# A change to a kernel

A Trainium2 kernel in raw Bass. Each change is traced through the code before it is run; then its result is given, and at the end why.

## The inputs

From the reference program:

~~~python
D_MODEL = 1024
BATCH = 1
SEQ = 256
DEPTH = 2
H_A = 8
DH_A = 128
D_CQ = 256
ROT_A = DH_A // 4
H_IDX = 8
D_IDX = 64
ROT_IDX = D_IDX // 4
TOPK_MAX = 256
Q_BLOCK = 128
ROPE_THETA = 500000.0
MAX_POS_OFFSET = 1024
N_R = 64
H_R = D_MODEL // N_R
D_R = H_R * N_R
LORA_W = 64
LORA_A = 64
LORA_V = 32
LORA_G = 128
GN_EPS = 64e-5
D_FF = ((8 * D_MODEL // 3 + 127) // 128) * 128
CONV_W = 3
LN_EPS = 1e-5
ATT_SIZES = (D_CQ, DH_A, DH_A, D_IDX, H_IDX)
RWKV_SIZES = (D_R, D_R, D_R, LORA_W, LORA_A, LORA_G)
N_ATT = sum(ATT_SIZES)
N_GATE = 2 * D_MODEL
N_RWKV = sum(RWKV_SIZES)
N_IN0 = N_ATT + N_GATE + N_RWKV
N_IN = N_IN0 + LORA_V
kernel_name = 'hybrid_dsa_rwkv7_deepnorm_trunk'
~~~

The reference program's inputs, by name, type and shape:

~~~text
x: float32 [1, 256, 1024]
positions: int32 [1, 256]
w_in0: float32 [1024, 5960]
w_in_rest: float32 [1, 1024, 5992]
b_gate: float32 [2, 2048]
g_cq: float32 [2, 256]
w_uq: float32 [2, 256, 1024]
w_iq: float32 [2, 256, 512]
g_ik: float32 [2, 64]
b_ik: float32 [2, 64]
w_oa: float32 [2, 1024, 1024]
mu_rwkv: float32 [2, 3328]
mu_vres: float32 [1, 32]
w0: float32 [2, 1024]
w2: float32 [2, 64, 1024]
a0: float32 [2, 1024]
a2: float32 [2, 64, 1024]
v0: float32 [1, 1024]
v2: float32 [1, 32, 1024]
g2: float32 [2, 128, 1024]
k_k: float32 [2, 1024]
k_a: float32 [2, 1024]
r_k: float32 [2, 16, 64]
g_lnx: float32 [2, 1024]
b_lnx: float32 [2, 1024]
w_ob: float32 [2, 1024, 1024]
w_out: float32 [2, 1024, 1024]
ln1_g: float32 [2, 1024]
ln1_b: float32 [2, 1024]
w_up: float32 [2, 1024, 5632]
conv_w: float32 [2, 3, 2816]
conv_b: float32 [2, 2816]
w_down: float32 [2, 2816, 1024]
ln2_g: float32 [2, 1024]
ln2_b: float32 [2, 1024]
~~~

## The kernel

This version passes the check below. Parts that the changes do not touch are left out, as marked.

~~~python
import math
from contextlib import ExitStack
import numpy as np
import concourse.bass as bass
from concourse import mybir
F32 = mybir.dt.float32
F32R = mybir.dt.float32r
I32 = mybir.dt.int32
U32 = mybir.dt.uint32
ALU = mybir.AluOpType
ACT = mybir.ActivationFunctionType
AX = mybir.AxisListType.X
P = 128
D = 1024
T = 256
# ... lines 16 to 19 left out
H_A, DH_A, D_CQ, ROT_A = 8, 128, 256, 32
H_IDX, D_IDX, ROT_IDX = 8, 64, 16
# ... lines 22 to 33 left out
NFR = ROT_A // 2 + ROT_IDX // 2
DECAY = math.exp(-0.5)
CH = 64
NCH = T // CH
# ... lines 38 to 63 left out
    return [("gate", i) for i in range(start, start + GATES_CHUNKS[g])]
def pairs_done(g, lev=None, c=None):
    ends = [(p, gap_of(g, 4 * i + 3)) for i, p in enumerate(round_pairs(g))]
    if c is None:
        return [p for p, n in ends if n < 14 and -(-(n - 3) // 2) == lev]
    return [p for p, n in ends if n >= 14 and (n - 14) // 3 == c]
def gate_slots(pairs):
    return [("gate", 2 * i + b) for i in pairs for b in range(2)]
def stream_order(layer):
    s = [("att", i) for i in range(5)]
    s += [("lora", 0), ("lora", 1)] + rkv_slots(0)[:2]
    s += [n for n in scores_order(layer) if isinstance(n, tuple)]
    s += gate_slots(range(GATES_FIRST))
    for g in range(GROUPS):
        if g + 1 < GROUPS:
            s += rkv_slots(g + 1)
        s += gate_slots([i for kind, i in gates_of(g)])
    s += [("oa", i) for i in range(KB)] + [("ob", i) for i in range(KB)] + [("out", i) for i in range(KB)]
    for i in range(FB):
        s += [("up", i), ("up", FB + i)]
    s += [("down", i) for i in range(FB)]
    return s
def scores_order(layer):
    k0, k1, v0, v1 = rkv_slots(0)[2:]
    fill = [("vres", 0)] * (layer > 0) + [k0, k1, v0]
    s = [fill[0], ("iq", 0), fill[1], "qiT", fill[2], "s0", "s1"] + fill[3:] + ([] if layer else [("uq", 0)])
    s += ["s2", "s3", ("uq", 0) if layer else ("uq", 1), "s4", "s5"] + [("uq", 1)] * layer + [v1]
    return s
def rkv_slots(g):
    return [("rkv", 8 * t + GB * g + b) for t in (RKV_ORDER if g else range(3)) for b in range(GB)]
SLOTS = [(l, *s) for l in range(DEPTH) for s in stream_order(l)]
SLOT_AT = {s: n for n, s in enumerate(SLOTS)}
SPLIT = ("oa", "ob", "out", "up", "down")
SPLITS = [s for s in SLOTS if s[1] in SPLIT and not (s[1] == "oa" and s[2] < 2 * OA_EARLY)]
SPLIT_AT = {s: m for m, s in enumerate(SPLITS)}
NS = 4
MIDS = [s for s in SLOTS if s[1] == "gate" and s[2] >= 2 * GATES_FIRST or s[1] == "rkv" and s[2] % KB >= GB
        or s[1] == "oa" and s[2] < 2 * OA_EARLY or s[1] == "lora" or s[1] == "rkv" and s[2] % KB < GB]
MID_AT = {s: m for m, s in enumerate(MIDS)}
NM = 2
MID_PER_LAYER = len(MIDS) // DEPTH
CPAR = [("b_gate", 16), ("mu", 27), ("w0", 8), ("a0", 8), ("v0", 8), ("k_k", 8), ("k_a", 8), ("r_k", 8),
        ("g_lnx", 8), ("b_lnx", 8), ("ln1_b", 8), ("ln2_b", 8), ("g_cq", 2), ("conv_w", 3 * FB), ("conv_b", FB)]
CPAR_AT = {n: sum(w for _, w in CPAR[:i]) for i, (n, _) in enumerate(CPAR)}
NCPAR = sum(w for _, w in CPAR)
DPAR = [("omu", 27), ("hw0", 8), ("ha0", 8), ("hv0", 8), ("hgate", 16), ("hka", 8), ("omhka", 8)]
# ... lines 110 to 116 stand in the diff
class Steps:
    def __init__(self, sem, names):
        self.sem, self.names, self.value, self.next = sem, names, {}, 0
        for r, steps in enumerate(names):
            for name in steps:
                self.value[r, name] = len(self.value) + 1
    def __call__(self, r, name):
        return self.sem, self.value[r, name]
    def inc(self, r, name):
        self.next += 1
        assert self.value[r, name] == self.next, (r, name, self.value[r, name], self.next)
        return self.sem, 1
def trunk(nc, x_in, pos_in, stream, lora_in, cpar_in, rpar_in, const_in, masks_in, out, x_dram, v_dram):
    ctx = ExitStack()
    with ctx:
        def sb(name, shape, dt=F32):
            return ctx.enter_context(nc.sbuf_tensor(name, shape, dt))
        rounded = {}
        def sb_or_parts(name, shape):
            with nc.sbuf_tensor(f"{name}_r", shape, F32R) as t:
                pass
            rounded[name] = t
            return sb(name, shape)
        def sem(name):
            return ctx.enter_context(nc.semaphore(name))
        ps = ctx.enter_context(nc.psum_tensor("ps", [P, 8, 512], F32))
        def bank(n):
            return ps[:, n, :]
        def units(n):
            return ps[:, n:n + 2, :].rearrange("p k (u s) -> p (k u) s", s=P)
        def unit64(n):
            return ps[:, n, :].rearrange("p (u s) -> p u s", s=CH)
        def half64(what, k):
            a = 4 * CH * ("W", "XW").index(what)
            return ps[:, 2 + k, a:a + 4 * CH].rearrange("p (u s) -> p u s", s=CH)
        def step64(n):
            return ps[:, n, 0:GB * CH].rearrange("p (b s) -> p b s", s=CH)
        def tok(n):
            return ps[:, n, :].rearrange("p (b t) -> p b t", t=T)
        ring = sb_or_parts("ring", [P, RING, D])
        x_tok = sb_or_parts("x_tok", [P, TT, D])
        xT = sb_or_parts("xT", [P, KB, T])
        gates = sb_or_parts("gates", [P, 2 * KB, T])
        yb = sb_or_parts("yb", [P, KB, T])
        oT = sb_or_parts("oT", [P, H_A, T])
# ... lines 162 to 168 left out
        const = sb_or_parts("const", [P, NCONST])
        masks = sb("masks", [P, 2, LEVELS, CH], U32)
        half = sb("half", [P, 16])
        p_tok = sb("p_tok", [P, TT, N_ATT])
        kid = sb("kid", [P, TT, 2, D_IDX])
        kirow = sb("kirow", [P, 2 * D_IDX])
        cqT = sb("cqT", [P, 2, T])
        kT = sb("kT", [P, T])
        kiT = sb("kiT", [P, 2, T])
        keep = sb("keep", [P, TT, T])
        small = sb("small", [P, 64])
        scratch = sb("scratch", [P, 1536])
        rel = scratch[:, 0:1024].rearrange("p (a n) -> p a n", a=2)
        qi_tok = rel
        lg = scratch[:, 0:768]
        pT = scratch[:, 768:1536].rearrange("p (a n) -> p a n", a=2)
        sines = sb("sines", [P, 2, TT, NFR])
        ang = sb("ang", [P, 3, TT, NFR])
        pos = sb("pos", [P, TT], I32)
        posf = sb("posf", [P, TT])
        ln = sb("ln", [P, TT, 24])
        rs_ks, vs_dC = sb_or_parts("rs_ks", [P, 2, GB, T]), sb_or_parts("vs_dC", [P, 2, GB, T])
        tha_kkn, X_Y = sb_or_parts("tha_kkn", [P, 2, GB, T]), sb_or_parts("X_Y", [P, 2, NU, CH])
        rs, ks = rs_ks[:, 0, :, :], rs_ks[:, 1, :, :]
        vs_own, dC = vs_dC[:, 0, :, :], vs_dC[:, 1, :, :]
        tha, kkn = tha_kkn[:, 0, :, :], tha_kkn[:, 1, :, :]
        dA, dB, tmp = sb("dA", [P, GB, T]), sb("dB", [P, GB, T]), sb("tmp", [P, GB, T])
        gT = sb("gT", [P, GB, T])
        arcs = [sb_or_parts(f"arc{i}", [P, NU, 2, CH]) for i in range(2)]
        arc = arcs[0]
        qiT = arc[:, :, :, :].rearrange("p (h a) b s -> p h (a b s)", h=4)
        vtmp = scratch[:, 1024:1536]
        b_k = sb_or_parts("b_k", [P, 2, NU, CH])
        nT_rb, ak_rk = sb_or_parts("nT_rb", [P, NU, 2, CH]), sb_or_parts("ak_rk", [P, NU, 2, CH])
        W_bt, kt_V = sb("W_bt", [P, 2, NU, CH]), sb("kt_V", [P, 2, NU, CH])
        b_of, k_of = b_k[:, 0, :, :], b_k[:, 1, :, :]
        nT, rb = nT_rb[:, :, 0, :], nT_rb[:, :, 1, :]
        ak, rk = ak_rk[:, :, 0, :], ak_rk[:, :, 1, :]
        W, bt = W_bt[:, 0, :, :], W_bt[:, 1, :, :]
        kt, Vc = kt_V[:, 0, :, :], kt_V[:, 1, :, :]
        X, Y = X_Y[:, 0, :, :], X_Y[:, 1, :, :]
        for name in ("o_hi0", "o_hi1", "yb_hi0", "yb_hi1", "w_hi2", "w_lo2"):
            rounded[name] = sb(name, [P, 4, T], F32R)
        sq = sb("sq", [P, NU, CH])
        akV = sq
        Zs, Qs, S = sb("Zs", [P, GB, CH]), sb("Qs", [P, GB, CH]), sb("S", [P, 2, GB, CH])
        Sa = sb("Sa", [P, GB, CH])
        diag = [t[:, :, :].rearrange("p a b -> p (a b)") for t in (Zs, Qs)]
        ktV = sb("ktV", [P, (NCH - 1) * GB, CH])
        pend = sb("pend", [P, 2, GB, NCH])
# ... lines 219 to 226 stand in the diff
        def words(name):
            t = rounded[name]
            if len(t.shape) == 3:
                return t[:, :, :].rearrange("p a b -> p (a b)")
            return t[:, :, :, :].rearrange("p a b c -> p (a b c)")
        def f32(parts):
            return parts.bitcast(F32)
        w_hi = [words(t) for t in ("tha_kkn", "b_k", "w_hi2", "arc0")]
        w_lo = [words(t) for t in ("rs_ks", "vs_dC", "w_lo2", "X_Y")]
        o_hi = [words(t) for t in ("o_hi0", "o_hi1")]
        yb_hi = [words(t) for t in ("yb_hi0", "yb_hi1")]
        mix_hi = [rounded["gates"][:, KB + i, :] for i in range(KB)]
        mix_lo = [rounded["gates"][:, i, :] for i in range(KB)]
        xT_hi, xT_lo = rounded["xT"], rounded["oT"]
        xr_hi = rounded["x_tok"][:, :, :].rearrange("p a b -> p (a b)")
        xr_lo = [rounded[f"yb_hi{j}"] for j in range(2)]
        hid_hi = [words(t)[:, T * i:T * i + T] for t in ("yb_hi0", "yb_hi1", "o_hi0", "o_hi1", "nT_rb", "ak_rk") for i in range(4)]
        hid_lo = ([rounded["gates"][:, i, :] for i in range(2 * KB)] + [rounded["yb"][:, i, :] for i in range(KB)])
        def block_of(t, i):
            return t[i // 4][:, T * (i % 4):T * (i % 4) + T]
        def blocks(t, i, n):
            return t[:, i:i + n, :].rearrange("p a b -> p (a b)")
        YB_RUNS = [[(0, 4), (4, 2)], [(6, 2)]]
        def yb_hi_run(i, n):
            return yb_hi[i // 4][:, T * (i % 4):T * (i % 4 + n)]
        conv = [dA, dB]
        def flat(t):
            return t[:, :, :].rearrange("p a b -> p (a b)")
        thv = W.rearrange("p (b c) s -> p b (c s)", b=GB)
        def by_unit(t):
# ... lines 257 to 263 stand in the diff
        def dp(name, i=0, n=1):
            a = DPAR_AT[name] + i
            return dpar[:, a:a + n]
        def q64(h):
            return slice(64 * h, 64 * h + 64)
        HEADS = (q64(0), q64(1))
        OTHER = (q64(1), q64(0))
        R = DEPTH * GROUPS
        L2 = range(DEPTH)
        lv = range(1, LEVELS)
        landed = [sem(f"slot{i}_landed") for i in range(RING)]
        slot_used = sem("slot_used")
        x_in_sbuf = [sem(f"x_half{t}_in_sbuf") for t in range(TT)]
        inputs_in = sem("inputs_in")
        lora_landed = sem("lora_landed")
        rows_landed = sem("rows_landed")
        stored = sem("stored")
        x_saved = sem("x_saved")
        x_back = sem("x_back")
        v_saved = sem("v_saved")
        v_back = sem("v_back")
        zeroed = sem("zeroed")
        tables_dve = sem("tables_dve")
        kid_half = sem("kid_half")
        rowsel_rounded = sem("rowsel_rounded")
        tables = sem("tables")
        def used(l, kind, i):
            return slot_used, SLOT_AT[l, kind, i] + 1
        def pair_slots(n):
            kind, i = n
            return {"lora": [("lora", 0), ("lora", 1)], "vres": [("vres", 0)],
                    "rkv": [("rkv", 8 * (i % 3) + GB * (i // 3) + b) for b in range(GB)],
                    "gate": [("gate", 2 * i), ("gate", 2 * i + 1)],
                    "oa": [("oa", 2 * i), ("oa", 2 * i + 1)], "ob": [("ob", 2 * i), ("ob", 2 * i + 1)],
                    "up": [("up", i), ("up", FB + i)]}[kind]
        pairs = []
        for l in L2:
            seen = []
            for s in stream_order(l):
                kind, i = s
                n = {"lora": ("lora", 0), "vres": ("vres", 0), "rkv": ("rkv", i % 8 // 2 * 3 + i // 8),
                     "gate": ("gate", i // 2), "oa": ("oa", i // 2), "ob": ("ob", i // 2),
                     "up": ("up", i % FB)}.get(kind)
                if n and n not in seen:
                    seen.append(n)
            pairs += [(l, n) for n in seen]
# ... lines 310 to 363 left out
        dve_att = Steps(sem("dve_att"), [["wi", "kst", "kmv"] + rope("rk") + ["cq", "kic", "ki"] + rope("rki") + rope("rqi")
# ... lines 365 to 367 left out
                                         + sum([[f"causal{t}"] + sum([[f"max{t}{i}", f"rep{t}{i}"] for i in range(8)], [])
# ... lines 369 to 372 left out
        pe_prep = Steps(sem("pe_prep"), [(["ss", "zw", "za"] if r % GROUPS else ["zw", "za", "ss"]) + (["zv"] if r >= GROUPS else []) + ["rnT", "rnx"]
# ... lines 374 to 376 left out
        dve_prep = Steps(sem("dve_prep"), [(["ss"] if r % GROUPS else []) + ["s", "cum", "cp"]
                                           + (["rnTh", "rnT", "pend"] if r % GROUPS else ["pend", "ss", "rnTh", "rnT"]) + [ "kkn", "k2", "kb", "arc", "bneg", "kp"]
# ... lines 379 to 402 left out
        def _(sp):
# ... lines 404 to 408 left out
            sp.dma_start(const[:, P:NCONST], const_in[:, P:NCONST]).then_inc(inputs_in, 16)
# ... lines 410 to 510 left out
        def _(pe):
# ... lines 512 to 515 left out
            def pair_pieces(l, n, rhs):
                d = pair_at[l, n]
                dst = tok(d % 2)
                def piece(b, name, k0):
                    if b == 0 and k0 == 0 and d >= 2:
                        pe.wait_ge(*pair_free(*pairs[d - 2]))
                    if (l, *name) in MID_AT:
                        m = MID_AT[l, *name] % MID_PER_LAYER
                        pe.wait_ge(*dve_mid(l, m))
                        hi, lo = mid_hi[m % NM], rounded["ring"][:, SLOT_AT[l, *name] % RING, :]
# ... lines 526 to 540 left out
            def o_parts(kb):
                return block_of(o_hi, kb), rounded["oT"][:, kb, :]
# ... lines 543 to 554 left out
            def split_blocks(l, n, rhs):
                d = pair_at[l, n]
                def block(b, name):
# ... lines 558 to 560 left out
                    for kb in range(KB):
# ... lines 562 to 564 left out
                        mm = product(tok(d % 2)[:, b, :], [x[:, kb * P:kb * P + P] for x in w], parts,
# ... lines 566 to 568 left out
            def turned_half(l, w, t):
# ... lines 570 to 576 left out
                for i in range(4):
                    for b in range(2):
                        dst = tok(banks[i])[:, b, t * P:t * P + P]
# ... lines 580 to 584 left out
                    if w == "T":
                        mm.then_inc(*pe_x.inc(l, f"T{t}{i}"))
                    elif t:
                        mm.then_inc(*pe_x.inc(l, f"U{i}"))
            def prep_1(r):
                l, g = divmod(r, GROUPS)
                if g == 0:
                    pe.wait_ge(*act_lora(l, "tanh"))
                    pe.wait_ge(lora_landed, 32 * (l + 1))
                    pe.wait_ge(*act_att(l, "qT"))
                else:
                    pe.wait_ge(*act_att(l, f"o{g - 1}"))
                for b in range(GB):
                    c = (GB * g + b) * P
                    zw = pe.matmul(tok(6)[:, b, :], lora_w[0:64, 0, c:c + P], lora[0:64, 0, :], start=True, stop=True)
                    if b == GB - 1:
                        zw.then_inc(*pe_prep.inc(r, "zw"))
                    za = pe.matmul(tok(7)[:, b, :], lora_w[64:128, 0, c:c + P], lora[64:128, 0, :], start=True, stop=True)
                za.then_inc(*pe_prep.inc(r, "za"))
            def prep_v(r):
                l, g = divmod(r, GROUPS)
                if l:
                    pe.wait_ge(*dve_par(l, "lsig"))
                    pe.wait_ge(*act_prep(r, "thw"))
                    for b in range(GB):
                        c = (GB * g + b) * P
                        mm = pe.matmul(tok(6)[:, b, :], lora_w[:, 2, c:c + P], lora[:, 2, :], start=True, stop=True)
                    mm.then_inc(*pe_prep.inc(r, "zv"))
            def prep_ss(r):
                l, g = divmod(r, GROUPS)
                if g == 0:
                    pe.wait_ge(*act_att(l, "qT"))
                else:
                    pe.wait_ge(*act_wkv(r - 1, "ktV"))
                pe.wait_ge(*act_prep(r, "kk2"))
                for b in range(GB):
                    for t in range(TT):
                        j = 2 * (GB * t + b)
                        mm = pe.matmul(bank(4)[:, j:j + 2], tmp[:, b, t * P:t * P + P], C["hsel"], start=True, stop=True)
                mm.then_inc(*pe_prep.inc(r, "ss"))
            def prep_rnT(r):
                pe.wait_ge(*pool_prep(r, "rn"))
                for t in range(TT):
                    mm = pe.transpose(bank(4)[0:4, P + t * P:2 * P + t * P], rn[:, 4 * t:4 * t + 4], ident)
                mm.then_inc(*pe_prep.inc(r, "rnT"))
# ... lines 630 to 638 stand in the diff
                if (r + 1) % GROUPS:
                    pe.wait_ge(*dve_att(r // GROUPS, f"lh{(r + 1) % GROUPS}"))
                else:
                    pe.wait_ge(*act_att(r // GROUPS, f"o{GROUPS - 1}"))
                mm = turned(unit64(6), yt)
                mm.then_inc(*pe_yT.inc(r, "yT"))
            def bonus(r):
                l, g = divmod(r, GROUPS)
                pe.wait_ge(*dve_prep(r, "rkk"))
                pe.wait_ge(*(act_y(r - 1, "yn") if g else dve_att(l, f"lg{g}")))
                pe.matmul(bank(6), C["bones"], flat(tmp), start=True, stop=True).then_inc(*pe_bonus.inc(r, "bonus"))
                for b in range(GB):
                    c = (GB * g + b) * P
                    mm = pe.matmul(tok(7)[:, b, :], lora_w[:, 1, c:c + P], lora[:, 1, :], start=True, stop=True)
                mm.then_inc(*pe_bonus.inc(r, "zg"))
            def att_logits(l, g):
                r = GROUPS * l + g
                pe.wait_ge(*act_wkv(r, "tokB"))
                for h in range(2):
                    pe.matmul(bank(6)[:, h * T:h * T + T], qT[:, 2 * g + h, P:T], kT[:, :], start=True, stop=True)
                for h in range(2):
                    mm = pe.matmul(bank(7)[:, h * P:h * P + P], qT[:, 2 * g + h, 0:P], kT[:, 0:P], start=True, stop=True)
                mm.then_inc(*pe_att.inc(l, f"lg{g}"))
            def att_probs(l, g):
                pe.wait_ge(*dve_att(l, f"pn{g}"))
                pe.wait_ge(*dve_bv(GROUPS * l + g, "bv"))
                pe.wait_ge(*act_g(GROUPS * l + g, "g"))
                for h in range(2):
                    b = bank(6 + h)
                    pe.transpose(b[:, 0:P], lg[:, 512 + h * P:512 + h * P + P], ident)
                    for s in range(2):
                        mm = pe.transpose(b[:, P + s * P:2 * P + s * P], lg[:, h * T + s * P:h * T + s * P + P], ident)
                mm.then_inc(*pe_att.inc(l, f"pT{g}"))
            def att_values(l, g):
                pe.wait_ge(*act_att(l, f"pT{g}"))
                v0, v1 = p_tok[:, 0, C_V:C_V + DH_A], p_tok[:, 1, C_V:C_V + DH_A]
                for h in range(2):
                    o = tok(6)[:, h, :]
                    pe.matmul(o[:, 0:P], v0, pT[:, h, 0:P], start=True, stop=True)
                    pe.matmul(o[:, P:T], v0, pT[:, h, P:2 * P], start=True, stop=False)
                    mm = pe.matmul(o[:, P:T], v1, pT[:, h, 2 * P:3 * P], start=False, stop=True)
                mm.then_inc(*pe_att.inc(l, f"o{g}"))
            def per_head(dst, left, right, u, start=True, stop=True):
                for q in HEADS:
                    mm = pe.matmul(dst[q], left[q, u, :], right[q], start=start, stop=stop)
# ... lines 684 to 816 left out
            for l in L2:
# ... lines 818 to 843 left out
                for kb in range(2):
                    for t in range(TT):
                        mm = pe.transpose(tok(6)[:, kb, t * P:t * P + P], p_tok[:, t, kb * P:kb * P + P], ident)
# ... lines 847 to 854 left out
                def vres():
# ... lines 856 to 858 left out
                    for kb in range(KB):
                        mm = pe.matmul(tok(d % 2)[:, 0, :], w[:, kb * P:kb * P + P], xT[:, kb, :],
# ... lines 861 to 879 left out
                def index_turned():
                    pe.wait_ge(*dve_att(l, "rqi"))
                    for i in range(4):
                        for t in range(TT):
                            mm = pe.transpose(tok(2 + i // 2)[:, i % 2, t * P:t * P + P], qi_tok[:, t, i * P:i * P + P], ident)
# ... lines 885 to 913 left out
                for h in range(H_A):
                    for t in range(TT):
                        mm = pe.transpose(tok(4 + h // 2)[:, h % 2, t * P:t * P + P],
# ... lines 917 to 948 left out
                def yb_parts(kb):
                    if kb in (0, 6):
                        pe.wait_ge(*dve_parts(l, f"yb{kb // 6}"))
                    return block_of(yb_hi, kb), rounded["yb"][:, kb, :]
# ... lines 953 to 987 left out
        def _(act):
            def shift_scaled(l, n, dst, blocks):
                act.wait_ge(*pair_done(l, n))
                src = tok(pair_at[l, n] % 2)
# ... lines 992 to 1012 left out
            def gate(l, i):
                act.wait_ge(*pair_done(l, ("gate", i)))
                src = tok(pair_at[l, ("gate", i)] % 2)
# ... lines 1016 to 1019 left out
            def xT_out(l):
                banks = x_banks(l, "T")
                for t in range(TT):
                    for i in (0, 2) if t else range(4):
                        act.wait_ge(*pe_x(l, f"T{t}{i}"))
                        dst, src = xT[:, 2 * i:2 * i + 2, t * P:t * P + P], tok(banks[i])[:, :, t * P:t * P + P]
# ... lines 1026 to 1032 left out
            def xU_out(l):
                for i in range(4):
                    act.wait_ge(*pe_x(l, f"U{i}"))
                    for b in range(2):
                        last = act.activation(xT_hi[:, 2 * i + b, :], tok(x_banks(l, "U")[i])[:, b, :], ACT.Identity,
# ... lines 1038 to 1057 left out
            def prep_tanh(r, what, bias, dst, src):
                g = r % GROUPS
                act.wait_ge(*pe_prep(r, {"thw": "zw", "tha": "za", "thv": "zv"}[what]))
                for b in range(GB):
                    last = act.activation(dst[:, b, :], tok(src)[:, b, :], ACT.Tanh, scale=0.5, bias=dp(bias, GB * g + b))
# ... lines 1063 to 1097 left out
            def att_o(l, g):
                act.wait_ge(*pe_att(l, f"o{g}"))
                act.copy(oT[:, 2 * g:2 * g + 2, :], tok(6)).then_inc(*act_att.inc(l, f"o{g}"))
# ... lines 1101 to 1124 left out
            for l in L2:
# ... lines 1126 to 1158 left out
                for kb in range(2):
                    last = act.activation(cqT[:, kb, :], tok(6)[:, kb, :], ACT.Identity, scale=cp(l, "g_cq", kb))
# ... lines 1161 to 1178 left out
                def index_turned():
                    act.wait_ge(*pe_att(l, "qiT"))
                    for i in range(2):
                        last = act.copy(qiT[:, 2 * i:2 * i + 2, :], tok(2 + i))
# ... lines 1183 to 1219 left out
                for i in range(4):
                    last = act.copy(qT[:, 2 * i:2 * i + 2, :], tok(4 + i))
# ... lines 1222 to 1233 left out
                for g in range(GROUPS):
# ... lines 1235 to 1238 left out
                    act.copy(Y, stack.unsqueeze(1).broadcast_to([P, NU, CH])).then_inc(*act_wkv.inc(r, "resetY"))
# ... lines 1240 to 1250 left out
                    for lev in range(LEVELS):
# ... lines 1252 to 1255 left out
                        if lev == 3:
# ... lines 1257 to 1259 left out
                            act.copy(gT[:, :, :], tok(7)).then_inc(*act_g.inc(r, "g"))
# ... lines 1261 to 1311 left out
                for i in range(4):
                    splits_up_to(l, KB_O + 2 * i + 2 + NS)
                    act.wait_ge(*dve_x(l, f"mix{i}"))
                    act.copy(rounded["gates"][:, KB + 2 * i:KB + 2 * i + 2, :], gates[:, 2 * i:2 * i + 2, :]
# ... lines 1316 to 1320 left out
                for i in range(FB):
# ... lines 1322 to 1326 left out
                    act.activation(c, tok(pair_at[l, n] % 2)[:, 0, :], ACT.Identity, scale=cp(l, "conv_w", 2 * FB + i),
# ... lines 1328 to 1339 left out
        def _(dve):
            def shift_add(l, n, dst, blocks):
                dve.wait_ge(*act_dense(l, n))
                src = tok(pair_at[l, n] % 2)
# ... lines 1344 to 1347 left out
            def mids_up_to(l, end):
                for m in range(dve_mid.next - l * MID_PER_LAYER, min(end, MID_PER_LAYER)):
                    k = SLOT_AT[MIDS[l * MID_PER_LAYER + m]] % RING
                    dve.wait_ge(*act_mid(l, m))
                    dve.tensor_tensor(rounded["ring"][:, k, :], ring[:, k, :], f32(mid_hi[m % NM][:, :]), ALU.subtract
# ... lines 1353 to 1370 left out
            def prep_decay(r):
# ... lines 1372 to 1376 left out
                dve.tensor_tensor_scan(flat(dB), C["scan"], flat(dA), 0.0, ALU.mult, ALU.add).then_inc(*dve_prep.inc(r, "cum"))
# ... lines 1378 to 1382 left out
            def prep_pend(r):
                dve.wait_ge(*act_prep(r, "P"))
                dve.tensor_copy(pend[:, r % 2, :, :], dA[:, :, CH - 1::CH]).then_inc(*dve_prep.inc(r, "pend"))
            def prep_rn(r):
                dve.wait_ge(*pe_prep(r, "rnT"))
                src = bank(4)[0:4, P:P + T]
                dve.tensor_copy(rn_parts[0:4, :], src).then_inc(*dve_prep.inc(r, "rnTh"))
                dve.wait_ge(*dve_prep(r, "rnTh"))
                dve.tensor_tensor(rn_parts[32:36, :], src, f32(rn_parts[0:4, :]), ALU.subtract
                                  ).then_inc(*dve_prep.inc(r, "rnT"))
# ... lines 1393 to 1412 left out
            def prep_keys(r):
                l, g = divmod(r, GROUPS)
                dve.wait_ge(*pe_prep(r, "rnx"))
                for b in range(GB):
                    last = dve.scalar_tensor_tensor(out=kkn[:, b, :], in0=ks[:, b, :], scalar=cp(l, "k_k", GB * g + b),
                                                    in1=tok(4)[:, b, :], op0=ALU.mult, op1=ALU.mult)
# ... lines 1419 to 1443 left out
            def masked(r, name, dst, src):
                both = const[:, CONST_AT["strict"]:CONST_AT["strict"] + 2 * CH]
                dve.tensor_tensor(dst[:, :, :, :].rearrange("p u a s -> p u (a s)"), units(src),
                                  both.unsqueeze(1).broadcast_to([P, NU, 2 * CH]), ALU.mult).then_inc(*dve_wkv.inc(r, name))
            def mask_of(which, lev, n):
                return masks[:, which, lev, :].unsqueeze(1).broadcast_to([P, n, CH])
# ... lines 1450 to 1454 left out
            def grams(r):
                dve.wait_ge(*pe_wkv(r, "gramB"))
                dve.wait_ge(*act_wkv(r, "resetY"))
                dve.copy_predicated(Y, mask_of(0, 0, NU), units(2)[:, :, 0:CH]).then_inc(*dve_wkv.inc(r, "Y0"))
# ... lines 1459 to 1485 left out
            def chunk_s(r, c):
# ... lines 1487 to 1495 left out
                dve.tensor_tensor(S[:, c % 2, :, :], Sa[:, :, :], pend[:, r % 2, :, c:c + 1].broadcast_to([P, GB, CH]), ALU.mult
# ... lines 1497 to 1501 left out
            def y_center(r):
# ... lines 1503 to 1507 left out
                dve.tensor_tensor(yt[:, :, :], yt[:, :, :], g8[:, 1, :].unsqueeze(2).broadcast_to([P, NU, CH]), ALU.add
# ... lines 1509 to 1512 left out
            def y_scale(r):
                dve.wait_ge(*pool_y(r, "rstd"))
                dve.tensor_tensor(yt[:, :, :], yt[:, :, :], g8[:, 4, :].unsqueeze(2).broadcast_to([P, NU, CH]), ALU.mult
# ... lines 1516 to 1561 left out
            def mix_rest(l, i):
                dve.wait_ge(*act_parts(l, f"mix{i}"))
                parts = rounded["gates"]
# ... lines 1565 to 1567 left out
            def layer_norm(l, w, kind, n):
# ... lines 1569 to 1629 left out
                for i in range(4):
                    dve.wait_ge(*act_x(l, f"U{i}"))
                    for b in range(2):
                        last = dve.scalar_tensor_tensor(out=xT_lo[:, 2 * i + b, :], in0=tok(banks[i])[:, b, :],
# ... lines 1634 to 1642 left out
            def x_columns(l):
                for i in (1, 3):
                    dve.wait_ge(*pe_x(l, f"T1{i}"))
                    dst, src = xT[:, 2 * i:2 * i + 2, P:T], tok(x_banks(l, "T")[i])[:, :, P:T]
# ... lines 1647 to 1656 left out
            magic = 1.5 * 2 ** 23
            x_columns(0)
            dve.wait_ge(inputs_in, 16 * 4)
            dve.tensor_copy(posf[:, :], pos[:, :]).then_inc(tables_dve, 1)
            dve.wait_ge(tables_dve, 1)
            for t in range(TT):
                last = dve.tensor_scalar(ang[:, 0, t, :], C["freq"], posf[:, t:t + 1], None, ALU.mult)
            last.then_inc(tables_dve, 1)
            dve.wait_ge(tables_dve, 2)
            a0, a1 = ang[:, 0, :, :], ang[:, 1, :, :]
            dve.tensor_scalar(a1, a0, 1.0 / turn, magic, ALU.mult, ALU.add).then_inc(tables_dve, 1)
            dve.wait_ge(tables_dve, 3)
            dve.tensor_scalar(a1, a1, magic, None, ALU.subtract).then_inc(tables_dve, 1)
            for i, c in enumerate((c1, c2, c3)):
                dve.wait_ge(tables_dve, 4 + i)
                dve.scalar_tensor_tensor(out=a0, in0=a1, scalar=-c, in1=a0, op0=ALU.mult, op1=ALU.add).then_inc(tables_dve, 1)
            dve.wait_ge(tables_dve, 7)
            dve.tensor_scalar(a0, a0, math.pi, -math.pi, ALU.min, ALU.max).then_inc(tables_dve, 1)
            dve.wait_ge(tables_dve, 8)
            dve.scalar_tensor_tensor(out=a1, in0=a0, scalar=-1.0, in1=a0, op0=ALU.mult, op1=ALU.max).then_inc(tables_dve, 1)
            dve.wait_ge(tables_dve, 9)
            dve.tensor_scalar(a1, a1, -1.0, math.pi / 2, ALU.mult, ALU.add).then_inc(tables, 1)
            for l in L2:
                r0 = GROUPS * l
                if l:
                    dve.wait_ge(*act_dense(l - 1, ("gate", 7)))
                dve.tensor_scalar(dp("omu", 0, 27), cp(l, "mu", 0, 27), -1.0, 1.0, ALU.mult, ALU.add)
                for a, b, n in (("hw0", "w0", 8), ("ha0", "a0", 8), ("hv0", "v0", 8), ("hgate", "b_gate", 16), ("hka", "k_a", 8)):
                    dve.tensor_scalar(dp(a, 0, n), cp(l, b, 0, n), 0.5, None, ALU.mult)
                dve.tensor_scalar(dp("omhka", 0, 8), cp(l, "k_a", 0, 8), -0.5, 1.0, ALU.mult, ALU.add
                                  ).then_inc(*dve_par.inc(l, "dpar"))
                dve.wait_ge(*act_parts(l, "xr"))
                for j in range(2):
                    last = dve.tensor_tensor(xr_lo[j][:, :, :].rearrange("p a b -> p (a b)"), blocks(xT, 4 * j, 4),
                                             f32(xr_hi[:, 4 * T * j:4 * T * j + 4 * T]), ALU.subtract)
                last.then_inc(*dve_parts.inc(l, "xr"))
                mids_up_to(l, NM)
                dve.wait_ge(*act_att(l, "p"))
                dve.tensor_scalar(p_tok[:, :, C_IW:C_IW + H_IDX], p_tok[:, :, C_IW:C_IW + H_IDX],
                                  H_IDX ** -0.5 * D_IDX ** -0.5, None, ALU.mult).then_inc(*dve_att.inc(l, "wi"))
                for t in range(TT):
                    last = dve.bn_stats(ln[:, t, 0:6], p_tok[:, t, C_IK:C_IK + D_IDX])
                last.then_inc(*dve_att.inc(l, "kst"))
                dve.wait_ge(*dve_att(l, "kst"))
                for t in range(TT):
                    last = dve.bn_aggr(ln[:, t, 12:14], ln[:, t, 0:6])
# ... lines 1703 to 1711 stand in the diff
                rotate(l, "rk", kv[:, :, :, 0:16], kv[:, :, :, 16:32], 0, 16, 1).then_inc(*dve_att.inc(l, "rk"))
                mids_up_to(l, 4)
                shift_add(l, ("lora", 0), lora[:, 0:2, :], [24, 25])
                dve.wait_ge(*pool_att(l, "rs"))
                for t in range(TT):
                    last = dve.tensor_scalar(p_tok[:, t, 0:D_CQ], p_tok[:, t, 0:D_CQ], small[:, 8 + t:9 + t], None, ALU.mult)
                last.then_inc(*dve_att.inc(l, "cq"))
                dve.wait_ge(lora_landed, 32 * (l + 1))
                ik = p_tok[:, :, C_IK:C_IK + D_IDX]
                for t in range(TT):
                    last = dve.scalar_tensor_tensor(out=ik[:, t, :], in0=ik[:, t, :], scalar=ln[:, t, 12:13],
                                                    in1=kirow[:, 0:D_IDX], op0=ALU.subtract, op1=ALU.mult)
                last.then_inc(*dve_att.inc(l, "kic"))
                dve.wait_ge(*dve_att(l, "kic"))
                for t in range(TT):
                    last = dve.scalar_tensor_tensor(out=ik[:, t, :], in0=ik[:, t, :], scalar=small[:, 10 + t:11 + t],
                                                    in1=kirow[:, D_IDX:2 * D_IDX], op0=ALU.mult, op1=ALU.add)
                last.then_inc(*dve_att.inc(l, "ki"))
                dve.wait_ge(*dve_att(l, "ki"))
                dve.wait_ge(*dve_att(l, "rk"))
                ikh = ik.rearrange("p t (h f) -> p t h f", h=1)
                rotate(l, "rki", ikh[:, :, :, 0:8], ikh[:, :, :, 8:16], 16, 8, 1,
                       out1=kid[:, :, 0:1, 0:8], out2=kid[:, :, 0:1, 8:16])
                dve.tensor_copy(kid[:, :, 0, 16:64], ik[:, :, 16:64]).then_inc(kid_half, 1)
                dve.wait_ge(kid_half, l + 1)
                dve.tensor_copy(kid[:, :, 1, :], kid[:, :, 0, :]).then_inc(*dve_att.inc(l, "rki"))
                mids_up_to(l, 5)
                dve.wait_ge(*act_lora(l, "tanh"))
                dve.tensor_scalar(lora[:, 1, :], lora[:, 1, :], 0.5, 0.5, ALU.mult, ALU.add)
                dve.tensor_copy(vtmp[:, 0:1], const[:, 0:1]).then_inc(*dve_par.inc(l, "lsig"))
                rkv(l, 0, 0)
                mids_up_to(l, 6)
                def index_queries():
                    dve.wait_ge(*act_att(l, "qi"))
                    qv = qi_tok.rearrange("p t (h f) -> p t h f", h=H_IDX)
                    rotate(l, "rqi", qv[:, :, :, 0:8], qv[:, :, :, 8:16], 16, 8, H_IDX).then_inc(*dve_att.inc(l, "rqi"))
                def queries(j):
                    dve.wait_ge(*act_att(l, f"q{j}"))
                    dve.wait_ge(*dve_att(l, "rqi" if j == 0 else "rq0"))
                    qv = q_tok[j].rearrange("p t (h f) -> p t h f", h=4)
                    rotate(l, f"rq{j}", qv[:, :, :, 0:16], qv[:, :, :, 16:32], 0, 16, 4).then_inc(*dve_att.inc(l, f"rq{j}"))
                def scores_of(i):
                    dve.wait_ge(*act_att(l, f"s{i}"))
                    heads, t = (range(4 * i, 4 * i + 4), 0) if i < 2 else (range(2 * (i - 2), 2 * (i - 2) + 2), 1)
                    n = P * (t + 1)
                    for j, h in enumerate(heads):
# ... lines 1758 to 1794 left out
                def topk(t, halfway=None):
                    dve.wait_ge(*dve_att(l, f"s{t}{H_IDX - 1}"))
                    kp = keep[:, t, 0:P * (t + 1)]
                    dve.tensor_tensor(keep[:, t, t * P:t * P + P], keep[:, t, t * P:t * P + P], C["causal"], ALU.add
                                      ).then_inc(*dve_att.inc(l, f"causal{t}"))
                    for i in range(TOPK // 8):
                        if i == 5 and halfway:
                            halfway()
                        dve.wait_ge(*dve_att(l, f"causal{t}" if i == 0 else f"rep{t}{i - 1}"))
# ... lines 1804 to 1811 left out
                    dve.tensor_tensor(keep[:, t, t * P:t * P + P], keep[:, t, t * P:t * P + P], C["causal"], ALU.add
                                      ).then_inc(*dve_att.inc(l, f"keep{t}"))
                def o_low(i):
                    dve.wait_ge(*act_parts(l, f"o{i}"))
                    dve.tensor_tensor(blocks(rounded["oT"], 4 * i, 4), blocks(oT, 4 * i, 4), f32(o_hi[i]), ALU.subtract
# ... lines 1817 to 1898 left out
                def yb_low(j):
                    dve.wait_ge(*act_parts(l, f"yb{j}"))
                    for i, n in YB_RUNS[j]:
                        last = dve.tensor_tensor(blocks(rounded["yb"], i, n), blocks(yb, i, n), f32(yb_hi_run(i, n)),
# ... lines 1903 to 1925 left out
                    a = flat2(gates[:, 2 * i:2 * i + 2, :])
                    dve.tensor_tensor(a, a, dst, ALU.add).then_inc(*dve_x.inc(l, f"mix{i}"))
                    if i:
                        mix_rest(l, i - 1)
                mix_rest(l, 3)
                splits_up_to(l, KB_O + 2 * KB)
                layer_norm(l, "A", "out", KB)
                for i in range(FB):
                    n = ("up", i)
                    c, th = conv[i % 2][:, 0, :], conv[i % 2][:, 1, :]
                    src = tok(pair_at[l, n] % 2)
                    for k in (1, 2):
                        dve.wait_ge(*(act_dense(l, n) if k == 1 else dve_dense(l, (n, "conv1"))))
                        dve.scalar_tensor_tensor(out=c[:, k:T], in0=src[:, 0, 0:T - k], scalar=cp(l, "conv_w", (2 - k) * FB + i),
                                                 in1=c[:, k:T], op0=ALU.mult, op1=ALU.add
                                                 ).then_inc(*dve_dense.inc(l, (n, "conv1" if k == 1 else "conv")))
                    splits_up_to(l, KB_O + 2 * KB + 2 * i + 1 + NS)
                    dve.wait_ge(*act_dense(l, (n, "tanh")))
                    dve.scalar_tensor_tensor(out=c, in0=th, scalar=1.0, in1=c, op0=ALU.add, op1=ALU.mult
                                             ).then_inc(*dve_dense.inc(l, (n, "silu")))
                    dve.wait_ge(*dve_dense(l, (n, "silu")))
                    dve.scalar_tensor_tensor(out=th, in0=c, scalar=0.5, in1=src[:, 1, :], op0=ALU.mult, op1=ALU.mult
                                             ).then_inc(*dve_dense.inc(l, (n, "whole")))
                    splits_up_to(l, KB_O + 2 * KB + 2 * i + 2 + NS)
                    dve.wait_ge(*act_dense(l, (n, "hi")))
                    dve.tensor_tensor(hid_lo[i], th, f32(hid_hi[i]), ALU.subtract).then_inc(*dve_dense.inc(l, n))
                splits_up_to(l, per_layer)
                layer_norm(l, "B", "down", FB)
def _blocks(w):
    n = -(-w.shape[1] // P) * P
    w = np.pad(w, ((0, 0), (0, n - w.shape[1])))
    return w.reshape(KB, P, n // P, P).transpose(2, 1, 0, 3).reshape(n // P, P, D)
def _rows(w):
    return w.reshape(-1, P, D)
def _halves(w):
    return w.reshape(2, P, -1, 512).transpose(2, 1, 0, 3).reshape(-1, P, D)
def _columns(v):
    return v.reshape(-1, P).T
def _consts():
    c = np.zeros((P, NCONST), np.float32)
    at = {n: slice(CONST_AT[n], CONST_AT[n] + w) for n, w in CONST}
    p, s = np.arange(P)[:, None], np.arange(CH)[None]
    c[:, at["ident"]] = np.eye(P)
    c[:, at["stack"]] = p % CH == s
    c[:, at["strict"]] = p % CH < s
    c[:, at["incl"]] = p % CH <= s
# ... lines 1972 to 1979 stand in the diff
    c[:, at["freq"]] = np.array(f)
    m = np.zeros((P, 2, LEVELS, CH), np.uint32)
    for lev in range(LEVELS):
        n = 1 << lev
        row, colm = p % CH, s
        upper = (row // (2 * n) == colm // (2 * n)) & (row % (2 * n) < n) & (colm % (2 * n) >= n)
        lower = (row // (2 * n) == colm // (2 * n)) & (row % (2 * n) >= n) & (colm % (2 * n) < n)
        m[:, 0, lev], m[:, 1, lev] = upper, lower
    return c, m.reshape(P, -1)
def kernel(**inputs):
    import concourse.bacc as _bacc
    from concourse.bass_utils import run_bass_kernel_spmd as _run
    a = {n: np.asarray(v) for n, v in inputs.items()}
    stream = []
    cpar = np.zeros((P, DEPTH, NCPAR), np.float32)
    lora = np.zeros((DEPTH, P, 3, D), np.float32)
    rpar = np.zeros((DEPTH, 4 * D + 2 * D_IDX), np.float32)
    for l in range(DEPTH):
        w_in = a["w_in0"] if l == 0 else a["w_in_rest"][l - 1]
        rw = w_in[:, N_ATT + N_GATE:N_IN0]
        parts = {"att": _blocks(w_in[:, :N_ATT]), "gate": _blocks(w_in[:, N_ATT:N_ATT + N_GATE]),
                 "rkv": _blocks(rw[:, :3 * D]), "lora": _blocks(rw[:, 3 * D:]), "vres": _blocks(w_in[:, N_IN0:]),
                 "iq": _halves(a["w_iq"][l]), "uq": _halves(a["w_uq"][l]),
                 "oa": _blocks(a["w_oa"][l]), "ob": _blocks(a["w_ob"][l]), "out": _rows(a["w_out"][l]),
                 "up": _blocks(a["w_up"][l]), "down": _rows(a["w_down"][l])}
        stream += [parts[kind][i] for kind, i in stream_order(l)]
        mu = np.zeros(27 * P, np.float32)
        mu[:N_RWKV] = a["mu_rwkv"][l]
        v0 = np.zeros(D, np.float32)
        if l:
            mu[N_RWKV:N_RWKV + LORA_V] = a["mu_vres"][l - 1]
            v0 = a["v0"][l - 1]
            lora[l, :LORA_V, 2] = a["v2"][l - 1]
        for name, v in (("mu", mu), ("v0", v0), *((n, a[n][l]) for n, _ in CPAR if n not in ("mu", "v0"))):
            c = _columns(np.asarray(v).reshape(-1))
            cpar[:, l, CPAR_AT[name]:CPAR_AT[name] + c.shape[1]] = c
        lora[l, :LORA_W, 0], lora[l, LORA_W:, 0], lora[l, :, 1] = a["w2"][l], a["a2"][l], a["g2"][l]
        rpar[l] = np.concatenate([a[n][l] for n in ("ln1_g", "ln1_b", "ln2_g", "ln2_b", "g_ik", "b_ik")])
    const, masks = _consts()
    arrays = {"x_dram": a["x"][0], "pos_dram": np.ascontiguousarray(a["positions"][0].reshape(TT, P).T),
              "stream_dram": np.stack(stream), "lora_dram": lora.reshape(DEPTH, P, 3 * D),
              "cpar_dram": cpar.reshape(P, -1), "rpar_dram": rpar, "const_dram": const, "masks_dram": masks}
    nc = _bacc.Bacc("TRN2", target_bir_lowering=False, num_devices=1)
    args = []
    for name, v in arrays.items():
        arrays[name] = v = np.ascontiguousarray(v)
# ... lines 2026 to 2032 left out
~~~

## The check

Each version is built for the chip and then run in the instruction-level simulator with its race detector on. The run must end, and the outputs must be finite and agree with the reference within bounds. A version can fail by a data race, a semaphore race, a deadlock, NaN or inf, wrong values, a read of memory that it has not written, or a refusal by the build. The simulator fills memory that was never written with NaN and refuses most reads of bytes that still belong to an earlier tile.

## Change 1, to the kernel above

~~~diff
--- before.py
+++ after.py
@@ -110,7 +110,7 @@
 DPAR_AT = {n: sum(w for _, w in DPAR[:i]) for i, (n, _) in enumerate(DPAR)}
 NDPAR = sum(w for _, w in DPAR)
 CONST = [("ident", 128), ("stack", 64), ("strict", 64), ("incl", 64), ("hsel", 2), ("bones", 128),
-         ("rowsel", 256), ("scan", 512), ("causal", 128), ("freq", NFR)]
+         ("rowsel", 512), ("scan", 512), ("causal", 128), ("freq", NFR)]
 CONST_AT = {n: sum(w for _, w in CONST[:i]) for i, (n, _) in enumerate(CONST)}
 NCONST = sum(w for _, w in CONST)
 LEVELS = 6
@@ -219,8 +219,6 @@
         yt = sb("yt", [P, NU, CH])
         bv = sb("bv", [P, GB, T])
         ssm, rn = sb("ssm", [P, 8]), sb("rn", [P, 8])
-        rnT = sb_or_parts("rnT", [40, T])
-        rn_parts = rounded["rnT"]
         g8 = sb("g8", [P, 5, NU])
         q_tok = [gates[:, 4 * j:4 * j + 4, :].rearrange("p (a b) s -> p a (b s)", a=TT) for j in range(2)]
         lnrow = [t[:, :, :, :].rearrange("p a u s -> p (a u s)") for t in (W_bt, kt_V)]
@@ -257,7 +255,7 @@
             return t.rearrange("p b (c s) -> p (b c) s", s=CH)
         C = {n: const[:, CONST_AT[n]:CONST_AT[n] + w] for n, w in CONST}
         ident, stack = C["ident"], C["stack"]
-        rowsel = rounded["const"][:, CONST_AT["rowsel"]:CONST_AT["rowsel"] + 2 * P]
+        rowsel, rn_parts = [rounded["const"][0:64, CONST_AT["rowsel"] + a:CONST_AT["rowsel"] + a + T] for a in (0, T)]
         def cp(layer, name, i=0, n=1):
             a = CPAR_AT[name] + i
             return cpar[:, layer, a:a + n]
@@ -630,9 +628,9 @@
             def prep_rnx(r):
                 pe.wait_ge(*dve_prep(r, "rnT"))
                 if r == 0:
-                    pe.wait_ge(rowsel_rounded, 1)
+                    pe.wait_ge(rowsel_rounded, 2)
                 for b in range(GB):
-                    mm = pe.matmul(tok(4)[:, b, :], rowsel[0:40, b * P:b * P + P], rn_parts[:, :], start=True, stop=True)
+                    mm = pe.matmul(tok(4)[:, b, :], rowsel[0:40, b * P:b * P + P], rn_parts[0:40, :], start=True, stop=True)
                 mm.then_inc(*pe_prep.inc(r, "rnx"))
             def y_back(r):
                 pe.wait_ge(*dve_y(r, "yr"))
@@ -1703,9 +1701,10 @@
                 last.then_inc(*dve_att.inc(l, "kmv"))
                 dve.wait_ge(tables, 2)
                 if l == 0:
-                    dve.tensor_scalar(rn_parts[0:40, :], const[0:40, CONST_AT["scan"]:CONST_AT["scan"] + T], 0.0, None, ALU.mult)
-                    dve.tensor_copy(rowsel[0:40, :], C["rowsel"][0:40, :]).then_inc(rowsel_rounded, 1)
+                    dve.tensor_copy(rn_parts, f32(rn_parts))
+                    dve.tensor_copy(rowsel[32:64, :], f32(rowsel[0:32, :])).then_inc(rowsel_rounded, 1)
                     dve.wait_ge(rowsel_rounded, 1)
+                    dve.tensor_copy(rowsel[0:32, :], f32(rowsel[0:32, :])).then_inc(rowsel_rounded, 1)
                 kv = p_tok[:, :, C_K:C_K + ROT_A].rearrange("p t (h f) -> p t h f", h=1)
                 if l:
                     dve.wait_ge(*act_y(r0 - 1, "yn"))
@@ -1972,8 +1971,7 @@
     c[:, at["hsel"]] = p // CH == np.arange(2)[None]
     c[:, at["bones"]] = p // CH == np.arange(P)[None] // CH
     col = np.arange(512)[None]
-    for a in (0, 32):
-        c[a:a + 4, at["rowsel"]] = np.arange(4)[:, None] == 2 * (col[:, 0:256] // P) + col[:, 0:256] % P // CH
+    c[:8, at["rowsel"]] = np.arange(8)[:, None] == 2 * (col // P) + col % P // CH
     c[:, at["scan"]] = col % CH != 0
     c[:, at["causal"]] = np.where(np.arange(P)[None] <= p, 0, NEG)
     f = [THETA ** (-2 * i / ROT_A) for i in range(ROT_A // 2)] + [THETA ** (-2 * i / ROT_IDX) for i in range(ROT_IDX // 2)]
~~~

### Trace

1. The hunks, in order.
 - `CONST`: `rowsel` grows from 256 to 512 columns. `CONST_AT` of `scan`, `causal` and `freq` moves by 256, and `NCONST` grows by 256.
 - The SBUF tensor `rnT` [40, T] and its F32R twin `rn_parts` go.
 - `rowsel` and `rn_parts` become two F32R views, partitions 0:64, columns 0:256 and 256:512 of the `rowsel` field of `rounded["const"]`.
 - `prep_rnx`: PE waits for `rowsel_rounded` 2 and slices `rn_parts[0:40, :]`.
 - DVE set-up at l == 0: two instructions become three, with two increments of `rowsel_rounded`.
 - `_consts`: rows 0 to 7 of 512 columns are filled, in place of rows 0:4 and 32:36 of 256.

2. Space and load. The constants gain 256 × 4 = 1024 bytes per partition. The removed `rnT` was T × 4 = 1024 bytes, reserved on every partition although it had 40 rows. The sum is unchanged. The load `sp.dma_start(const[:, P:NCONST], const_in[:, P:NCONST])` takes its end from `NCONST`, so it carries the wider field, and all 128 rows of it are written. `c` starts as `np.zeros`, so rows 8 to 127 of the field arrive as zeros.

3. The new pattern. `np.arange(8)[:, None] == 2 * (col // P) + col % P // CH` has shape [8, 512] and fits `c[:8, ...]`. Column 0 gives 0, column 64 gives 1, column 128 gives 2, column 255 gives 3, column 256 gives 4, column 511 gives 7. So columns 0:256 hold the four selection rows in partitions 0:4, with zeros in partitions 4 to 127. Columns 256:512, the home of `rn_parts`, hold ones in partitions 4:8 and zeros elsewhere. Could those ones spoil the product? That depends on the matching rows of `rowsel`, taken up in step 6.

4. The DVE block at l == 0. `dve.tensor_copy(rn_parts, f32(rn_parts))` reads and writes the same [64, 256] region in place, rounding zeros and ones, which are exact. Could a two-port mode harm it? The VectorE page of the Trainium skill describes port 1 writing the second half while port 0 reads the first, which hurts shifted overlaps. Here each element's source and destination are the same address, so a port only overwrites what it has read. Both partition starts are 0.
 Next, `tensor_copy(rowsel[32:64, :], f32(rowsel[0:32, :]))` reads partitions 0:32 and writes 32:64, with one input and equal counts of 32. Its columns are disjoint from those of the first copy. A start in another quadrant also occurs in `rn_parts[32:36, :]` written from `bank(4)[0:4, ...]`; it is a single-input instruction, so the two-input quadrant hazard does not arise.
 Then `dve.wait_ge(rowsel_rounded, 1)`, and the third copy rounds partitions 0:32 in place. It writes what the second one read; the wait for 1 is met by the second copy's completion. Its increment brings the value to 2.

5. Who wrote the bytes before these reads? `f32(rowsel...)` is a bitcast of `rounded["const"]`, while the DMA wrote them under the name `const`. `sb_or_parts` allocates the `_r` tensor, frees it, and at once allocates `const` with the same shape; the old code's `rounded["const"]` copy from `C["rowsel"]` was in place on that basis. The bytes therefore exist under the alias. Is the read ordered after the DMA? DVE executes `dve.wait_ge(inputs_in, 16 * 4)` before the table work, earlier in the same stream, and the DMA increments `inputs_in` by 16. The other increments of it stand in omitted lines, but the old copy read the same field behind the same wait. The read is ordered.

6. The matmul. `rowsel[0:40, b * P:b * P + P]` and `rn_parts[0:40, :]` both start at partition 0; K = 40, M = 128, N = 256, output `tok(4)[:, b, :]` within one bank. Row by row for b = 0 and b = 1:
 - rows 0:4: selection times `rnTh` values;
 - rows 4:8: `rowsel` zero times `rn_parts` one, giving 0;
 - rows 8:32: zero times zero;
 - rows 32:36: selection, copied from partitions 0:4, times the low parts;
 - rows 36:40: `rowsel` copied from partitions 4:8, zero, times zero.
 The sum is high plus low of the selected row, as intended. The ones of step 3 are finite and harmless. Every row read was written by a DVE instruction with F32R output: partitions 0:32 by the third copy, 32:64 by the second, `rn_parts` 0:64 by the first.

7. Semaphores and order against PE. For r == 0 PE waits `rowsel_rounded` 2; DVE is the only printed incrementer, 1 then 2, in order, under `if l == 0`, so it happens once. Does the first copy, with no increment, reach PE safely? The Trainium skill's PSUM page gives VectorE's queue as strict FIFO, and the second copy's increment follows it. PE additionally waits `dve_prep(r, "rnT")`. The block precedes the first round's `prep_rn`, so `rnTh` writes partitions 0:4 after the initial copy on the same queue, and after the DVE wait for 1. No cycle appears: the DVE block waits only on its own value 1, which the preceding copy provides.

8. Later rounds. `prep_rn(r)` writes `rn_parts[0:4, :]` and `[32:36, :]` at a new address but with the same waits. The write must follow the previous `rnx` read: DVE's `prep_keys` waits `pe_prep(r, "rnx")` before reading `tok(4)`, earlier on DVE's stream than the next round's `prep_rn`. Slices `rn_parts[0:4, :]` and `[32:36, :]` lie inside the 64-row view.

9. Other users of the moved field. `C["scan"]`, `C["causal"]` and `C["freq"]` go through `CONST_AT`, so they follow the shift; `strict`, `hsel` and `bones` precede `rowsel`. The old zeroing through `scan` is gone with its use. DVE writes only within the `rowsel` field, so no reader of neighbouring columns overlaps it. A hard-coded column of a moved field would sit in lines left out; none is printed.

10. Weighing. No fault survived. The riskiest new access is the in-place rounding of `rowsel[0:32]` after its copy to partitions 32:64, read by PE; `dve.wait_ge(rowsel_rounded, 1)` and PE's wait for 2 close it. What remains is whether some checker objects to reading the F32R alias through a bitcast. The forecast is that the version runs and agrees with the reference.

Verdict before the run: it passes the check (chance of passing: 88 in 100).

### Result

The version read memory that it had not written, or went out of bounds.

~~~text
RuntimeError: Attempt to read data for sbuf tensor const_r (id: 25) accessed memory that's potentially conflicting with
  - const (line 133, 
~~~

## Trying a fix

The message, cut after "line 133,", refuses a read through `const_r` (id 25), the F32R twin of `const`; line 133 is the `return` in `sb`, which allocates `const` over the same bytes. The constants arrive by DMA under `const`. The change then reads them as `f32(rn_parts)` and twice as `f32(rowsel[0:32, :])`. A bitcast changes the dtype but keeps the tensor `const_r`, under which nothing has yet been written. `dve.tensor_copy(rn_parts, f32(rn_parts))` comes first on DVE and sets the fault off; the next two copies repeat it. The old copy read `C["rowsel"]`, a view of `const`. A repair can read all three sources under `const` and keep the F32R writes. Later reads of `rn_parts` and `rowsel` follow writes through `const_r`, so the views can stay.

~~~diff
--- before.py
+++ after.py
@@ -1702,8 +1702,8 @@
                 dve.wait_ge(tables, 2)
                 if l == 0:
-                    dve.tensor_copy(rn_parts, f32(rn_parts))
-                    dve.tensor_copy(rowsel[32:64, :], f32(rowsel[0:32, :])).then_inc(rowsel_rounded, 1)
+                    dve.tensor_copy(rn_parts, C["rowsel"][0:64, T:2 * T])
+                    dve.tensor_copy(rowsel[32:64, :], C["rowsel"][0:32, 0:T]).then_inc(rowsel_rounded, 1)
                     dve.wait_ge(rowsel_rounded, 1)
-                    dve.tensor_copy(rowsel[0:32, :], f32(rowsel[0:32, :])).then_inc(rowsel_rounded, 1)
+                    dve.tensor_copy(rowsel[0:32, :], C["rowsel"][0:32, 0:T]).then_inc(rowsel_rounded, 1)
                 kv = p_tok[:, :, C_K:C_K + ROT_A].rearrange("p t (h f) -> p t h f", h=1)
                 if l:
~~~

Each set-up copy now reads DMA-written bytes under `const`, and its source has not yet been rewritten under `const_r`: the second copy writes only partitions 32:64, before the third rounds 0:32. PE then reads rows 0:40 that DVE wrote through `const_r`. Shapes stay 64 by 256 and 32 by 256; space and semaphore counts are unchanged. The remaining risk is an alias use in a left-out line, or a later fault the early refusal hid; a pass is likely. Chance of passing: 90 in 100.

The patched version passed the check.

The pass confirms that reading the three sources under `const` ends the refusal; the patched version was not run on a chip. The patch quiets the check: bytes, values, writes and order stay as they were, and nothing of the change or of any overlap is given up. The three reads were patched together, so none is proven alone. That the first copy sets off the refusal, and that nothing had been written through `const_r` before it, rests on the printed lines.

## Why change 1 failed

The deciding rule is the check's own: the simulator refuses most reads of bytes that still belong to an earlier tile, and ownership follows the tensor written through, not the address. Before the change, the set-up took both its sources from `const` and used the F32R names only as outputs. On a chip both names resolve to one address holding landed data behind `dve.wait_ge(inputs_in, 16 * 4)`, so by the code only the checker objects; not run on a chip.

The trace in hindsight. Step 5 went wrong. It asked who wrote the bytes, noted that the DMA wrote them as `const`, then concluded "The bytes therefore exist under the alias." Sharing an address was taken for ownership under the second name, and step 10 left the bitcast alias as a mere remainder. The removed line `dve.tensor_copy(rowsel[0:40, :], C["rowsel"][0:40, :])` showed the difference: its source is a view of `const`, and only its output is the F32R view. The old zeroing likewise read `const[0:40, ...]`, and `rounded["ring"][:, k, :]` is still written from `ring[:, k, :]`. Step 5's remark that the old copy was in place missed this.

Step 4 passed the same operands while testing exactness, overlap, quadrants and the wait, but not which tensor owned the bytes. Its "single-input instruction" holds for the new copy; the `rn_parts[32:36, :]` write that it cites is a `tensor_tensor` with two inputs, one in PSUM and one in SBUF, which changes nothing here.

To carry over. When a change reads an SBUF region through a second tensor allocated over the same bytes, check that the bytes were last written under that name; a bitcast of the alias still counts as the alias, and a matching address does not satisfy the simulator.
